# A change to a kernel

A Trainium2 kernel in raw Bass. Each change is traced through the code before it is run; then its result is given, and at the end why.

## The inputs

From the reference program:

~~~python
D_MODEL = 1024
BATCH = 1
SEQ = 1024
DEPTH = 2
DEC_BATCH = 8
DEC_SEQ = 1
PAST_LEN = 2048
PAGE_SIZE = 128
N_MIXERS = 2
N_ATTN_LAYERS = (DEPTH + 1) // 2
N_CONV_LAYERS = DEPTH // 2
N_HEADS = 16
HEAD_DIM = D_MODEL // N_HEADS
CONV_WIDTH = 3
D_FF = -(-8 * D_MODEL // (3 * 256)) * 256
Q_BLOCK = 128
RMS_EPS = 1e-6
FORGET_BIAS_INIT = 3.0
NEG_INF = -1e30
kernel_name = "fox_shortconv_hybrid_step"
_drawn_inputs = setup_inputs
def setup_inputs(seed: int = 0) -> dict:
    key = jax.random.key(seed)
    ks = jax.random.split(key, 24)
    n_pages = PAST_LEN // PAGE_SIZE
    n_used = DEC_BATCH * n_pages
    n_pool = n_used + (n_used + 3) // 4
    f32 = jnp.float32
    nrm = lambda k, shape, scale: jax.random.normal(k, shape, f32) * scale
    page_table = jax.random.permutation(ks[6], n_pool)[:n_used].reshape(DEC_BATCH, n_pages).astype(jnp.int32)
    return {
        "x_prompt": nrm(ks[0], (BATCH, SEQ, D_MODEL), 1.0),
        "x_sample": nrm(ks[1], (DEC_BATCH, DEC_SEQ, D_MODEL), 1.0),
        "cache_k": nrm(ks[2], (N_ATTN_LAYERS, n_pool, PAGE_SIZE, N_HEADS, HEAD_DIM), 1.0),
        "cache_v": nrm(ks[3], (N_ATTN_LAYERS, n_pool, PAGE_SIZE, N_HEADS, HEAD_DIM), 1.0),
        "cache_logf": jax.nn.log_sigmoid(FORGET_BIAS_INIT + nrm(ks[4], (N_ATTN_LAYERS, n_pool, PAGE_SIZE, N_HEADS), 1.0)),
        "state_conv": nrm(ks[5], (N_CONV_LAYERS, DEC_BATCH, CONV_WIDTH - 1, D_MODEL), 1.0),
        "page_table": page_table,
        "norm_mix": 1.0 + nrm(ks[7], (DEPTH, D_MODEL), 0.02),
        "norm_ffn": 1.0 + nrm(ks[8], (DEPTH, D_MODEL), 0.02),
        "w_ffn_in": nrm(ks[9], (DEPTH, D_MODEL, 2 * D_FF), D_MODEL ** -0.5),
        "w_ffn_out": nrm(ks[10], (DEPTH, D_FF, D_MODEL), D_FF ** -0.5),
        "norm_final": 1.0 + nrm(ks[11], (D_MODEL,), 0.02),
        "attn_w_qkvf": nrm(ks[12], (N_ATTN_LAYERS, D_MODEL, 3 * D_MODEL + N_HEADS), D_MODEL ** -0.5),
        "attn_b_f": FORGET_BIAS_INIT + nrm(ks[13], (N_ATTN_LAYERS, N_HEADS), 0.1),
        "attn_w_o": nrm(ks[14], (N_ATTN_LAYERS, D_MODEL, D_MODEL), D_MODEL ** -0.5),
        "conv_w_in": nrm(ks[15], (N_CONV_LAYERS, D_MODEL, 3 * D_MODEL), D_MODEL ** -0.5),
        "conv_kernel": nrm(ks[16], (N_CONV_LAYERS, CONV_WIDTH, D_MODEL), CONV_WIDTH ** -0.5),
        "conv_w_out": nrm(ks[17], (N_CONV_LAYERS, D_MODEL, D_MODEL), D_MODEL ** -0.5),
    }
def setup_inputs(seed=0):
    import zlib
    import numpy as np
    out = dict(_drawn_inputs(seed))
    spreads = {}
    factors = {}
    for name, (base, spread) in spreads.items():
        noise = np.random.default_rng([zlib.crc32(name.encode()), seed]).standard_normal(out[name].shape)
        drawn = base * np.exp(spread * noise) if base else spread * noise
        out[name] = __import__('jax').numpy.asarray(drawn.astype(out[name].dtype))
    for name, factor in factors.items():
        out[name] = (out[name] * factor).astype(out[name].dtype)
    return out
~~~

## The kernel

This version passes the check below. Parts that the changes do not touch are left out, as marked.

~~~python
from contextlib import ExitStack, contextmanager
import concourse.bass as bass
from concourse import mybir
F32 = mybir.dt.float32
F32R = mybir.dt.float32r
BF16 = mybir.dt.bfloat16
I32 = mybir.dt.int32
ALU = mybir.AluOpType
ACT = mybir.ActivationFunctionType
X_AXIS = mybir.AxisListType.X
P = 128
NEG_INF = -1e30
# ... lines 13 to 37 left out
):
    _, S, D = x_prompt.shape
    NSEQ = x_sample.shape[0]
    _, POOL, PAGE, H, DH = cache_k.shape
    NPG = page_table.shape[1]
    DFF = w_ffn_out.shape[1]
    T = S + NSEQ
    KT = D // P
    TT = S // P
    NB = 3
    TB = T // NB
    BANK = 512
    NPAIR = H // 2
    QS = DH ** -0.5
    NPAGES = NSEQ * NPG
    KSLOT, VSLOT = 3, 3
    HID = DFF // P
    CHUNKS = [6, 6, 5, 5]
    UNITS = [(7, 0), (7, 1), (6, 0), (6, 1), (5, 0), (5, 1), (4, 0), (4, 1), (3, 0), (2, 0), (1, 0), (0, 0)]
# ... lines 57 to 69 stand in the diff
    assert DH * 2 == P and NPG == 16 and NPAGES == P and sum(CHUNKS) == HID
    x_tok = x_prompt.rearrange("o (t p) d -> p (o t) d", p=P)
    x_smp = x_sample.rearrange("b o d -> (b o) d")
    k_pages = cache_k.rearrange("l g p h d -> (l g) p (h d)")
    v_pages = cache_v.rearrange("l g p h d -> (l g) p (h d)")
    logf_pages = cache_logf.rearrange("l g p h -> (l g) (p h)")
    w_qkvf = attn_w_qkvf.rearrange("l k n -> (l k) n")
    w_o = attn_w_o.rearrange("l k n -> (l k) n")
    w_cin = conv_w_in.rearrange("l k n -> (l k) n")
    w_cout = conv_w_out.rearrange("l k n -> (l k) n")
    w_in = [w_ffn_in[l, :, :] for l in range(2)]
# ... lines 81 to 89 left out
    with ctx:
# ... lines 91 to 112 left out
        ones = sb("ones", [P, P], F32)
# ... lines 114 to 117 left out
        s_bias = sb("s_bias", [P, H, NPAGES], F32, att)
# ... lines 119 to 129 left out
        pages_sb = sb("pages_sb", [1, NPAGES], I32, att)
        with ExitStack() as front:
# ... lines 132 to 141 left out
            lf = sb("lf", [P, PAGE * H], F32, front)
            lc = sb("lc", [P, PAGE * H], F32, front)
# ... lines 144 to 156 left out
            tot = sb("tot", [P, H], F32, front)
            mask_f = sb("mask_f", [P, P], F32, front)
        with ExitStack() as loop:
            vpage = sb("vpage", [P, VSLOT, D], F32, loop)
            kpage = sb("kpage", [P, KSLOT, D], F32, loop)
            q_bc = sb("q_bc", [P, D], F32, loop)
            s_raw = sb("s_raw", [P, NPG, H], F32, loop)
# ... lines 164 to 183 left out
            z = sb("z", [P, NPG + 1, H], F32, loop)
            ps = sb("ps", [P, NPG + 1, H], F32, loop)
# ... lines 186 to 219 left out
        lf_in = sem("lf_in")
# ... lines 221 to 251 left out
        lgt = sem("lgt")
        ncd = sem("ncd")
        q4d = [sem(f"q4d{r}") for r in range(3)]
# ... lines 255 to 261 left out
        lct = sem("lct")
# ... lines 263 to 297 left out
        kin = [sem(f"kin{n}") for n in range(KSLOT)]
        vin = [sem(f"vin{n}") for n in range(VSLOT)]
# ... lines 300 to 349 left out
        def phase(i, n):
            return (NSLOT * i + n - BASE) // PACE, (NSLOT * i + n - BASE) % PACE
# ... lines 352 to 355 left out
        def _(sp):
# ... lines 357 to 379 left out
            def load_q(n):
                if n > 0:
                    sp.wait_ge(w_lod[w_slot(n - 1)], w_count(n - 1))
                sp.dma_start(raw[0][:, :, :], w_tile(w_qkvf, 0, KT, n % 3 * D + n // 3 * P)).then_inc(w_raw[0], 16)
            def load_p(m):
                if m >= VSLOT:
                    sp.wait_ge(vfr, m - VSLOT + 1)
                sp.dma_start(vpage[:, m % VSLOT, :], w_qkvf[m % KT * P:(m % KT + 1) * P, m // KT * D:(m // KT + 1) * D])\
                  .then_inc(vin[m % VSLOT], 16)
            def page_id(n):
                return sp.value_load(pages_sb[0:1, bass.ds(n, 1)], min_val=0, max_val=POOL - 1)
            def load_k(n):
                if n >= KSLOT:
                    sp.wait_ge(kfr, n - KSLOT + 1)
                src = k_pages[bass.ds(page_id(n), 1), :, :].rearrange("a p n -> p (a n)")
                sp.dma_start(kpage[:, n % KSLOT, :], src).then_inc(kin[n % KSLOT], 16)
            def load_v(n):
                m = NPROJ + n
                sp.wait_ge(vfr, m - VSLOT + 1)
                src = v_pages[bass.ds(page_id(n), 1), :, :].rearrange("a p n -> p (a n)")
                sp.dma_start(vpage[:, m % VSLOT, :], src).then_inc(vin[m % VSLOT], 16)
            def load_query(b):
                if b > 0:
                    sp.wait_ge(kml, NPG * b)
                sp.dma_start(q_bc[:, :], q_spill[b:b + 1, :].to_broadcast([P, D])).then_inc(qbi, 16)
            load_q(0)
            sp.wait_ge(rsm, 1)
            sp.wait_ge(hst, 1)
            load_p(0)
            sp.wait_ge(vec_t, 1)
            load_p(1)
            load_p(2)
            for m in range(VSLOT, KT):
                load_p(m)
# ... lines 414 to 419 stand in the diff
            for g in range(KSLOT):
                load_k(g)
            sp.wait_ge(q4d[0], 1)
            for j in range(4):
                sp.dma_start(q_spill[:, 256 * j:256 * (j + 1)], qkv4[0][32 * j:32 * j + NSEQ, :]).then_inc(qsp, 16)
# ... lines 425 to 441 stand in the diff
                    sp.dma_start(dst[:, 256 * j:256 * (j + 1)], qkv4[r][32 * j:32 * j + NSEQ, :]).then_inc(out0, 16)
            def pair(i):
                for n in range(NSLOT):
                    if n == 1 and i < LAST:
                        load_q(3 * i + 5)
                    if n == 5 and i < LAST - 1:
                        load_q(3 * i + 6)
                    if n == 10 and i < LAST - 1:
                        load_q(3 * i + 7)
                    if i == LAST and n == 0:
                        wl[0].value = w_count(3 * NPAIR - 1) - 1
# ... lines 453 to 460 left out
                    if r == PACE - 1 and 1 <= b + 2 < NSEQ:
                        load_query(b + 2)
                    for g in range(NPAGES - KSLOT):
                        if KEY_AT[g] == slot:
                            load_k(g + KSLOT)
                    for m in range(NPROJ + NPAGES - VSLOT):
                        if VAL_AT[m] == slot:
                            if m + VSLOT < NPROJ:
                                load_p(m + VSLOT)
                            else:
                                load_v(m + VSLOT - NPROJ)
# ... lines 472 to 493 left out
            def ffn_loads(l):
                h0 = 0
                for n in CHUNKS:
                    with counted_loop(sp, 0, n, {wl[0]: 1, wl[1]: 1}) as j:
                        load_w(0, w_tile(w_in[l], 0, KT, j * P + h0 * P))
                        load_w(1, w_tile(w_in[l], 0, KT, j * P + (h0 * P + DFF)))
                    out_loads(w_out[l], h0 * P, n)
                    h0 += n
# ... lines 502 to 517 left out
        def _(gp):
# ... lines 519 to 521 left out
            def then(ins):
                ins.then_inc(po, 1)
                gp.wait_ge(po, steps.up())
            gp.memset(xs4[:, :], 0.0).then_inc(x_z, 1)
            gp.memset(eps[:, :], RMS_EPS)
            then(gp.memset(ones[:, :], 1.0))
            gp.affine_select(out=ident[:, :], in_=ones[:, :], compare_op=ALU.is_equal, fill=0.0, base=0,
                             pattern=[[-1, P]], channel_multiplier=1).then_inc(cst, 1)
            then(gp.memset(mask_f[:, :], 0.0))
            gp.affine_select(out=mask_f[:, :], in_=mask_f[:, :], compare_op=ALU.is_ge, fill=NEG_INF, base=0,
                             pattern=[[-1, P]], channel_multiplier=1).then_inc(cst, 1)
            then(gp.affine_select(out=suffix[:, :], in_=ones[:, :], compare_op=ALU.is_ge, fill=0.0, base=0,
                                  pattern=[[-1, P]], channel_multiplier=1))
            then(gp.affine_select(out=suffix[:, :], in_=suffix[:, :], compare_op=ALU.is_ge, fill=0.0, base=NPG - 1,
                                  pattern=[[NPG, NSEQ], [0, NPG]], channel_multiplier=-1))
            then(gp.affine_select(out=owner[:, :], in_=ones[0:NSEQ, :], compare_op=ALU.is_ge, fill=0.0, base=0,
                                  pattern=[[1, P]], channel_multiplier=-NPG))
            gp.affine_select(out=owner[:, :], in_=owner[:, :], compare_op=ALU.is_ge, fill=0.0, base=NPG - 1,
                             pattern=[[-1, P]], channel_multiplier=NPG).then_inc(cst, 1)
            then(gp.memset(sel_id[:, :], 0.0))
            for q in range(4):
                ins = gp.affine_select(out=sel_id[:, :], in_=sel_id[:, :], compare_op=ALU.not_equal, fill=1.0,
                                       base=-32 * q, pattern=[[-1, H]], channel_multiplier=1)
                if q < 3:
                    then(ins)
# ... lines 547 to 555 left out
            gp.tensor_scalar(negd[:, :], sel_id[:, 0:NSEQ], -1.0, -NEG_INF, ALU.add, ALU.mult).then_inc(mfd, 1)
            then(gp.memset(w_lo[0][:, :, :].bitcast(F32), 0.0))
# ... lines 558 to 560 left out
            gp.indirect_dma_start(out=lf[:, :], out_offset=None, in_=logf_pages,
                                  in_offset=bass.IndirectOffsetOnAxis(ap=page_col[:, 0:1], axis=0)).then_inc(lf_in, 16)
# ... lines 563 to 569 left out
            def add_squares(total, tile, first=False):
# ... lines 571 to 573 left out
                gp.tensor_tensor(total, total, tile, ALU.add).then_inc(sqa, 1)
# ... lines 575 to 582 left out
            def multiply(n):
                gp.wait_ge(kin[n % KSLOT], 16 * (n // KSLOT + 1))
                if n % NPG == 0:
                    gp.wait_ge(qbi, 16 * (n // NPG + 1))
                gp.tensor_tensor(kpage[:, n % KSLOT, :], kpage[:, n % KSLOT, :], q_bc[:, :], ALU.mult).then_inc(kml, 1)
# ... lines 588 to 590 left out
            def v_rows(i):
                gp.wait_ge(tkl, 2 * i + 2)
                gp.wait_ge(ktd, 16 * (i + 1))
                gp.tensor_tensor(tok[:, :, :].rearrange("p t (h d) -> p t h d", d=DH),
                                 v_pack[:, :, :, 0, :].bitcast(F32), v_pack[:, :, :, 1, :].bitcast(F32),
                                 ALU.add).then_inc(vtk, 1)
# ... lines 597 to 600 left out
            def sample_scores(b):
                gp.wait_ge(kfr, NPG * (b + 1))
                if b > 0:
                    gp.wait_ge(sa6, b)
                bias = s_bias[:, :, b * NPG:(b + 1) * NPG].rearrange("p h g -> p g h")
                gp.tensor_tensor(z[:, 0:NPG, :], s_raw[:, :, :], bias, ALU.add).then_inc(zad, 1)
            def multiply_for(slot):
                for n in range(NPAGES):
                    if KEY_AT[n] == slot:
                        multiply(n)
            multiply(0)
            low_q(2)
            multiply(1)
            low_query(0)
            multiply(2)
# ... lines 616 to 621 stand in the diff
                    slot = NSLOT * i + n
                    b, r = phase(i, n)
                    if n == 3:
                        v_rows(i)
                    if n == 1 and i < LAST:
                        low_q(3 * i + 4)
                    if n == 5 and i < LAST:
                        low_q(3 * i + 5)
                    if n == 10 and i < LAST - 1:
                        low_q(3 * i + 6)
                    if n == 13 and i < LAST:
                        low_keys(i + 1)
# ... lines 634 to 644 stand in the diff
                        gp.tensor_tensor(stile[:, :, :], stile[:, :, :],
                                         negd[:, :].unsqueeze(2).to_broadcast([P, NSEQ, H // 4]), ALU.add).then_inc(sn3, 1)
                    multiply_for(slot + 1)
            for i in range(NPAIR):
                pair(i)
            wh[0].value, wh[1].value = w_count(3 * NPAIR - 1), w_count(3 * NPAIR - 2)
            sq.value = sums.value = KT
            low(0)
            low(1)
            z3 = t2[:, 0:T]
            rsc = Count(rs)
            def out_lows(last=False, final=False):
# ... lines 657 to 662 left out
                if final:
                    gp.wait_ge(rs, rsc.up())
                    then(gp.memset(z3, 0.0))
# ... lines 666 to 698 left out
        def _(act):
# ... lines 700 to 703 left out
            def then(ins):
                ins.then_inc(ac, 1)
                act.wait_ge(ac, steps.up())
# ... lines 707 to 713 left out
            then(act.activation(junk[:, :], xs4[:, :], ACT.Square, accum_out=rstd4[:, 0:1]))
# ... lines 715 to 770 left out
            then(act.activation(et[:, :], zt[:, :], ACT.Abs))
# ... lines 772 to 819 left out
            def select(i):
                for h in range(2):
                    r = slice(h * DH, (h + 1) * DH)
                    ins = act.activation(sel[h][r, :], ones[r, :], ACT.Copy, scale=sel_id[r, 2 * i + h:2 * i + h + 1])
# ... lines 824 to 827 left out
            def sample_row(b):
                if b == 0:
                    act.wait_ge(sn4, 1)
                act.activation(z[:, NPG:NPG + 1, :], s_new[:, b:b + 1, :], ACT.Copy).then_inc(zrow, 1)
# ... lines 832 to 871 left out
            act.wait_ge(lgt, 2)
# ... lines 873 to 877 left out
            def sample_new():
                act.wait_ge(sn3, 1)
                for j in range(4):
                    r = slice(32 * j, 32 * (j + 1))
                    ins = act.activation(s_new[r, :, HQ * j:HQ * (j + 1)], stile[r, :, :], ACT.Copy)
                ins.then_inc(sn4, 1)
            def pair(i):
# ... lines 885 to 906 left out
                if i > 0:
                    store_output(i - 1, 0)
                sample(1)
                exponentials(i, 2)
                normalise(i, 7)
                sample(2)
                if not more:
                    high(0)
                exponentials(i, 3)
                total(i, 6)
                sample(3)
# ... lines 918 to 923 stand in the diff
                high_turned(i, 0)
                total(i, 5)
                store_values(i)
                sample(5)
                exponentials(i, 6)
                high_turned(i, 1)
                normalise(i, 5)
                sample(6)
                exponentials(i, 7)
                high_turned(i, 2)
                total(i, 4)
                sample(7)
                exponentials(i, 8)
                high_turned(i, 3)
                normalise(i, 4)
                sample(8)
                exponentials(i, 9)
                output_halves(i, 3)
# ... lines 942 to 949 stand in the diff
                    high(1)
                exponentials(i, 10)
                store_output(i, 3)
                high_turned(i, 5)
                normalise(i, 2)
                sample(10)
                exponentials(i, 11)
                high_turned(i, 6)
                normalise(i, 1)
                sample(11)
                if more:
# ... lines 961 to 1066 left out
        def _(pe):
# ... lines 1068 to 1104 left out
                for t in range(TT):
                    ins = pe.transpose(PS[:, base + t * P:base + (t + 1) * P], xtok[:, t, k * P:(k + 1) * P], ident[:, :])
                ins.then_inc(ftr, 1)
            def gate_step(k):
                pe.wait_ge(alo, k + 1)
                for n, (w, x) in enumerate(((w_hi[0], a_hi), (w_hi[0], a_lo), (w_lo[0], a_hi))):
                    for b in range(2):
                        ins = pe.matmul(bank(6 + b), w[:, k, :], x[:, k, b * BANK:(b + 1) * BANK],
                                        start=k == 0 and n == 0, stop=k == KT - 1 and n == 2)
                if k == KT - 1:
                    ins.then_inc(mm[0], 1)
# ... lines 1116 to 1128 stand in the diff
                                    vpage[:, m % VSLOT, 256 * j:256 * (j + 1)], start=k == 0, stop=k == KT - 1)
                ins.then_inc(vfr, 1)
            turn_x(0)
            turn_x(1)
            pe.wait_ge(wf_in, 16)
            pe.wait_ge(hsd, 1)
            for k in range(KT):
                ins = pe.matmul(PS[0:NSEQ, 0:H], hs[:, k, :], wf[:, k, :], start=k == 0, stop=k == KT - 1)
            pe.wait_ge(vec_d, 1)
# ... lines 1138 to 1146 stand in the diff
                proj_page(m)
            wlo[0].up()
            sq = Count(sqa)
            def sum_squares(total):
                for _ in range(KT):
                    sq.up()
                pe.wait_ge(sqa, sq.value)
                pe.matmul(bank(6), ones[:, :], total[:, 0:BANK], start=True, stop=True)
                pe.matmul(bank(7), ones[:, :], total[:, BANK:S], start=True, stop=True)
                pe.matmul(PS[:, RS_TAIL:RS_TAIL + NSEQ], ones[:, :], total[:, S:T], start=True, stop=True)\
                  .then_inc(rs, 1)
# ... lines 1158 to 1162 left out
            def sample_max(b):
# ... lines 1164 to 1166 left out
                else:
                    pe.wait_ge(q4d[2], 1)
                pe.transpose(PS[0:H, 7 * BANK + S_MAX:7 * BANK + S_MAX + P], zmax[:, :], ident[:, :]).then_inc(sa2, 1)
            def sample_spread(b):
                pe.wait_ge(sa3, b + 1)
                pe.matmul(bank(7, S_SPREAD, S_SPREAD + H), ones[0:H, :], mdiag[:, :], start=True, stop=True)\
                  .then_inc(sa4, 1)
            def sample_sum(b):
                pe.wait_ge(sa7, b + 1)
                for j in range(4):
                    ins = pe.matmul(quadrant(j, S_SUM, S_SUM + 1), psum_s[:, HQ * j:HQ * (j + 1)], ones[:, 0:1],
                                    start=True, stop=True)
                ins.then_inc(sa8, 1)
            def value_page(b, g):
                n = NPROJ + b * NPG + g
                if g == 0:
                    pe.wait_ge(sa6, b + 1)
                pe.wait_ge(vin[n % VSLOT], 16 * (n // VSLOT + 1))
                page_product(g, vpage[:, n % VSLOT, :])
# ... lines 1186 to 1190 left out
            def value_new():
                for j in range(4):
                    pe.matmul(quadrant(j, S_OUT, S_OUT + 256), ps[:, NPG, HQ * j:HQ * (j + 1)],
                              qkv4[2][:, :], start=False, stop=True)
            def sample_turn(b):
                pe.wait_ge(so1, b + 1)
                for c in range(2):
                    ins = pe.transpose(bank(7, S_OUT + c * P, S_OUT + (c + 1) * P), o_rows[:, c * P:(c + 1) * P],
                                       ident[:, :])
                ins.then_inc(so2, 1)
# ... lines 1201 to 1276 left out
            def pair(i):
# ... lines 1278 to 1283 left out
                for n in range(NSLOT):
# ... lines 1285 to 1301 left out
                            fill(1)
                        rest -= 3
                    b, r = phase(i, n)
                    if r == 0 and b > 0:
                        sample_turn(b - 1)
                    if r == 3 and b >= 0:
                        sample_spread(b)
                    if n > TURN:
                        values(i, n - TURN - 1)
                    if n >= TURN:
                        turn_block(i, n - TURN)
# ... lines 1313 to 1319 stand in the diff
                            else:
                                value_page((m - NPROJ) // NPG, (m - NPROJ) % NPG)
                    if r == PACE - 1 and b >= 0:
                        value_new()
                        sample_sum(b)
            def project(n, a, k0=0, k1=KT):
                for k in range(k0, k1):
                    projection(n, a, k)
            def turn_pages(g):
                if g == 0:
                    pe.wait_ge(lcb, 1)
# ... lines 1331 to 1333 left out
                for h in range(4 * g, 4 * g + 4):
                    ins = pe.transpose(bank(4 + g % 2, h % 4 * P, (h % 4 + 1) * P),
                                       lf[:, :].rearrange("p (r h) -> p r h", h=H)[:, :, h], ident[:, :])
                ins.then_inc(lbt, 1)
            project(0, 0, 0, 4)
            pe.wait_ge(gzc, 1)
            for t in range(TT):
                ins = pe.transpose(bank(0, P + t * H, P + (t + 1) * H), gz[:, t * P:(t + 1) * P], ident[0:H, 0:H])
            ins.then_inc(ztt, 1)
            project(0, 0, 4, 8)
            pe.wait_ge(dgd, 1)
            for n in range(2):
                ins = pe.matmul(bank(4 + n), ones[:, :], diag[:, 4 * n:4 * n + 4, :].rearrange("p t c -> p (t c)"),
# ... lines 1347 to 1357 stand in the diff
              .then_inc(lco, 1)
            project(1, 1)
            turn_pages(0)
            turn_pages(1)
            project(2, 0)
# ... lines 1363 to 1370 stand in the diff
            def out_product(kts, fresh=False):
                open_product(0, fresh)
                product_steps(0, b_hi, b_lo, range(kts - 1), kts, bl)
                open_product(1, fresh)
                product_steps(1, b_hi, b_lo, range(2), kts)
                product_steps(0, b_hi, b_lo, [kts - 1], kts, bl)
                product_steps(1, b_hi, b_lo, range(2, kts), kts)
                with counted_loop(pe, 1, KT // 2, {wlo[0]: 1, wlo[1]: 1, evd[0]: 1, evd[1]: 1}) as i:
                    product(0, b_hi, b_lo, kts)
                    product(1, b_hi, b_lo, kts)
            def next_norm():
# ... lines 1382 to 1389 left out
            def final_product(kts):
# ... lines 1391 to 1415 left out
                for t in range(TT):
                    pe.matmul(bank(3, t, t + 1), t2[:, t * P:(t + 1) * P], ones[:, 0:1], start=True, stop=True)
                pe.matmul(PS[0:NSEQ, 3 * BANK + TT:3 * BANK + TT + 1], t2[:, S:T], ones[:, 0:1], start=True, stop=True)\
# ... lines 1419 to 1450 left out
        def _(dve):
            steps = Count(dv)
            def then(ins):
                ins.then_inc(dv, 1)
                dve.wait_ge(dv, steps.up())
            done = [Count(mm[s]) for s in range(2)]
            ah, rqc, rrc = ctr(ahi, rq, rr)
            def low_normed(m, x, norm):
# ... lines 1459 to 1465 left out
                dve.scalar_tensor_tensor(out=out, in0=x, scalar=g, in1=hi.bitcast(F32), op0=ALU.mult,
# ... lines 1467 to 1472 left out
            def read_out(s, out, scale=1.0):
                dve.wait_ge(mm[s], done[s].up())
                return dve.scalar_tensor_tensor(out=blocks(out), in0=group(s), scalar=scale, in1=blocks(rinv[:, :]),
                                                op0=ALU.mult, op1=ALU.mult)
# ... lines 1477 to 1480 left out
            dve.tensor_copy(ident_b[:, :], ident[:, :])
            dve.tensor_copy(mask_b[:, :], mask_f[:, :])
            dve.memset(bank(1), 1.0).then_inc(b7d, 1)
            dve.wait_ge(hst, 1)
            dve.tensor_copy(xsr[:, :, :].rearrange("p k b -> p (k b)"),
                            PS[:, 7 * BANK:7 * BANK + KT * NSEQ]).then_inc(xsd, 1)
            dve.wait_ge(rsm, 1)
            dve.reciprocal(rstd4[:, 0:1], rstd4[:, 1:2]).then_inc(rs4, 1)
            dve.wait_ge(vec_d, 1)
            dve.wait_ge(xsd, 1)
# ... lines 1491 to 1496 stand in the diff
                    if m >= 3:
                        dve.wait_ge(xsp[m % 3], 16 * (m // 3))
                        dve.wait_ge(alo, m - 2)
                    base = (2 + 2 * (m % 2)) * BANK
                    dve.tensor_copy(xf[m % 3][:, :], PS[:, base:base + S]).then_inc(fev, 1)
                if m > 0:
                    dve.wait_ge(fev, m)
                    dve.wait_ge(ahi, ah.up())
# ... lines 1505 to 1518 stand in the diff
            dve.wait_ge(r8d, 1)
            dve.tensor_tensor(zt[:, 0:TT * H].rearrange("p (t h) -> p t h", h=H),
                              bank(0, P, P + TT * H).rearrange("p (t h) -> p t h", h=H),
                              rstd8[:, :].unsqueeze(2).to_broadcast([P, TT, H]), ALU.mult)
            then(dve.tensor_scalar(zt[0:NSEQ, TT * H:(TT + 1) * H], bank(0, 0, H)[0:NSEQ], rstd4[0:NSEQ, 0:1], None, ALU.mult))
            z3v = zt[:, :].rearrange("p (t h) -> p t h", h=H)
            dve.tensor_tensor(z3v, z3v, bf_bc[:, :].unsqueeze(1).to_broadcast([P, TT + 1, H]), ALU.add).then_inc(zzd, 1)
            dve.wait_ge(rs, 1)
            dve.tensor_copy(rinv[:, 0:S], PS[:, 4 * BANK:6 * BANK]).then_inc(rvd, 1)
            dve.wait_ge(fa, 1)
            dve.tensor_scalar(wt[:, :], et[:, :], 1.0, None, ALU.add).then_inc(wtd, 1)
            def evacuate(n, a):
# ... lines 1531 to 1544 left out
                dve.scalar_tensor_tensor(out=dst[:, x], in0=bank(2 + a), scalar=QS if r == 0 else 1.0, in1=rinv[:, x],
                                         op0=ALU.mult, op1=ALU.mult).then_inc(eva, 1)
            def key_page(n):
                dve.wait_ge(kml, n + 1)
                dve.tensor_reduce(s_raw[:, n % NPG, :], kpage[:, n % KSLOT, :].rearrange("p (h d) -> p h d", d=DH),
                                  X_AXIS, ALU.add).then_inc(kfr, 1)
# ... lines 1551 to 1558 left out
            def sample_shift(b):
                dve.wait_ge(sa4, b + 1)
                dve.tensor_tensor(z[:, :, :], z[:, :, :], bank(7, S_SPREAD, S_SPREAD + H).unsqueeze(1).to_broadcast([P, NPG + 1, H]),
                                  ALU.subtract).then_inc(sa5, 1)
            def sample_sums(b):
                dve.wait_ge(sa6, b + 1)
                dve.tensor_reduce(psum_s[:, :], ps[:, :, :].rearrange("p g h -> p h g"), X_AXIS, ALU.add).then_inc(sa7, 1)
            def sample_scale(b):
                dve.wait_ge(sa8, b + 1)
                then(dve.reciprocal(rl[:, :], bank(7, S_SUM, S_SUM + 1)))
                dve.tensor_scalar(o_rows[:, :], bank(7, S_OUT, S_OUT + 256), rl[:, 0:1], None, ALU.mult).then_inc(so1, 1)
            def sample_output(b):
                dve.wait_ge(so2, b + 1)
                for c in range(2):
                    for e in range(2):
                        r = slice(e * DH, (e + 1) * DH)
                        src = bank(7, S_OUT + c * P, S_OUT + (c + 1) * P).rearrange("p (j n) -> p j n", n=32)
                        dst = o_smp[:, :, b:b + 1].rearrange("p (j c) b -> p j (c b)", c=2)
                        ins = dve.tensor_copy(dst[r, :, c:c + 1], src[r, :, 2 * c + e:2 * c + e + 1])
                ins.then_inc(sa9, 1)
            def maxima(i, n):
# ... lines 1580 to 1586 left out
                if c == 1:
                    then(ins)
# ... lines 1589 to 1600 left out
            def output_sums(i, jj):
# ... lines 1602 to 1605 left out
                for h in range(2):
                    r = slice(h * DH, (h + 1) * DH)
                    dve.tensor_tensor(o_part[j % 2][r, :], bank(6, 256 * h, 256 * (h + 1))[r], o_tmp[r, :], ALU.add)\
# ... lines 1609 to 1620 left out
            dve.wait_ge(fa, 2)
            then(dve.tensor_scalar(wt[:, :], wt[:, :], 1.0, None, ALU.subtract))
            then(dve.tensor_scalar(mt[:, :], wt[:, :], 0.0, None, ALU.is_equal))
            then(dve.tensor_tensor(wt[:, :], wt[:, :], mt[:, :], ALU.add))
            then(dve.reciprocal(wt[:, :], wt[:, :]))
            then(dve.tensor_tensor(wt[:, :], wt[:, :], et[:, :], ALU.mult))
            then(dve.tensor_tensor(wt[:, :], wt[:, :], nt[:, :], ALU.mult))
            then(dve.tensor_tensor(et[:, :], et[:, :], mt[:, :], ALU.mult))
            then(dve.tensor_tensor(wt[:, :], wt[:, :], et[:, :], ALU.add))
            dve.scalar_tensor_tensor(out=lt[:, :], in0=zt[:, :], scalar=0.0, in1=wt[:, :], op0=ALU.min, op1=ALU.subtract)\
               .then_inc(ltd, 1)
# ... lines 1632 to 1650 stand in the diff
            then(dve.tensor_copy(tot[:, :], bank(0, 32, 32 + H)))
            dve.tensor_tensor(lf[:, :].rearrange("p (r h) -> p r h", h=H),
                              tot[:, :].unsqueeze(1).to_broadcast([P, PAGE, H]),
                              lc[:, :].rearrange("p (r h) -> p r h", h=H), ALU.subtract).then_inc(lcb, 1)
            evacuate(1, 1)
            key_page(1)
            for n in range(2):
                dve.wait_ge(lbt, n + 1)
                dve.tensor_copy(s_bias[:, 4 * n:4 * n + 4, :].rearrange("p h g -> p (h g)"), bank(4 + n % 2)).then_inc(lbe, 1)
            key_page(2)
            evacuate(2, 0)
            for n in range(2, 4):
                dve.wait_ge(lbt, n + 1)
# ... lines 1664 to 1669 stand in the diff
                    b, r = phase(i, n)
                    if r == 0 and b > 0:
                        sample_output(b - 1)
                    if 0 <= b < NSEQ:
                        if r == 1:
                            sample_tops(b)
                        if r == 2:
                            sample_maxima(b)
                        if r == 3:
                            sample_shift(b)
                        if r == 4:
                            sample_sums(b)
# ... lines 1682 to 1694 stand in the diff
                    if r == PACE - 1 and b >= 0:
                        sample_scale(b)
                maxima(i, 0)
                keys(0)
                if i > 0:
                    output_sums(i - 1, 0)
                low_values(i)
                scale(0)
                maxima(i, 1)
                keys(1)
                scale(1)
# ... lines 1706 to 1762 left out
                scale(12)
                keys(13)
                low_turned(i, 8)
                scale(13)
                keys(14)
                output_sums(i, 1)
                low_turned(i, 9)
                scale(14)
                if more:
                    evacuate(3 * i + 5, 0)
                if more:
# ... lines 1774 to 1779 stand in the diff
            bh = Count(bhi)
            dve.wait_ge(sa9, NSEQ)
            for m in range(KT + 1):
                if m < KT:
                    if m >= 4:
                        dve.wait_ge(blo, m - 3)
                    dve.wait_ge(oin[m % 4], 16 * (m // 4 + 1))
                    dve.tensor_copy((t0, t1, t2, t3)[m % 4][:, S:T], o_smp[:, m, :]).then_inc(oas, 1)
                if m > 0:
                    dve.wait_ge(oas, m)
                    dve.wait_ge(bhi, bh.up())
# ... lines 1791 to 1798 left out
            def final_adds():
                g = NORMS["final"]
                for m in range(KT):
                    s = m % 2
                    dve.wait_ge(mm[s], done[s].up())
                    dve.tensor_tensor(blocks(x_res[:, m, :]), group(s), blocks(x_res[:, m, :]), ALU.add).then_inc(ev[s], 1)
# ... lines 1805 to 1807 left out
                    dve.tensor_scalar((t0, t1)[m % 2][:, :], x_res[:, m, :], vecs[:, m, g:g + 1], None, ALU.mult)\
                       .then_inc(yt, 1)
                dve.tensor_tensor(smp_g[:, :, :], x_res[:, :, S:T], vecs[:, :, g:g + 1].to_broadcast([P, KT, NSEQ]),
                                  ALU.mult).then_inc(ysm, 1)
# ... lines 1812 to 1816 left out
                for t in range(0, TT, 2):
                    dve.tensor_scalar(y_tok[:, t, :], y_tok[:, t, :], r_col[:, t:t + 1], None, ALU.mult).then_inc(yrv, 1)
                dve.tensor_scalar(y_smp[:, :], PS[0:NSEQ, 0:D], r_col[0:NSEQ, TT:TT + 1], None, ALU.mult).then_inc(yrv, 1)
            def out_adds(norm=None):
# ... lines 1821 to 1823 left out
                with counted_loop(dve, 0, KT // 2, per) as i:
                    for s in range(2):
                        x = tile(x_res, 2 * i + s)
                        dve.wait_ge(mm[s], done[s].up())
                        dve.tensor_tensor(blocks(x), group(s), blocks(x), ALU.add).then_inc(ev[s], 1)
# ... lines 1829 to 1835 left out
            def ffn(norm):
                for c, n in enumerate(CHUNKS):
                    with counted_loop(dve, 0, n, {done[0]: 1, done[1]: 1, evc[0]: 1, evc[1]: 1, sl: 1, prc: 1,
# ... lines 1839 to 1845 left out
                        dve.tensor_tensor(t1[:, :], t1[:, :], t0[:, :], ALU.mult).then_inc(prd, 1)
# ... lines 1847 to 1854 left out
            then(dve.memset(t2[:, 0:2], 0.0))
            bh.value = bh.value + HID
            with counted_loop(dve, 0, KT // 2, {done[0]: 3, done[1]: 3, evc[0]: 3, evc[1]: 3, prc: 2, bh: 2, bl: 2,
                                                steps: 2 * 6}) as i:
                for m in range(2):
# ... lines 1860 to 1870 left out
                    then(dve.tensor_tensor(t2[:, 2:T + 2], t2[:, 2:T + 2], t1[:, :], ALU.mult))
                    dve.tensor_copy(conv_rows[:, bass.ds(f, 1), :].rearrange("p a r -> p (a r)"), t2[:, S:T + 2])\
                       .then_inc(cvt, 1)
                    then(dve.tensor_scalar(t3[:, :], t2[:, 2:T + 2], vec(TAP + 2), None, ALU.mult))
                    then(dve.scalar_tensor_tensor(out=t3[:, 0:S], in0=t2[:, 1:S + 1], scalar=vec(TAP + 1),
                                                  in1=t3[:, 0:S], op0=ALU.mult, op1=ALU.add))
                    then(dve.scalar_tensor_tensor(out=t3[:, 0:S], in0=t2[:, 0:S], scalar=vec(TAP),
                                                  in1=t3[:, 0:S], op0=ALU.mult, op1=ALU.add))
                    for j in (1, 0):
                        prev = vec(PREV, 24).rearrange("p (b j) -> p b j", j=2)[:, :, j]
                        then(dve.scalar_tensor_tensor(out=t3[:, S:T], in0=prev, scalar=vec(TAP + j),
                                                      in1=t3[:, S:T], op0=ALU.mult, op1=ALU.add))
                    dve.tensor_tensor(t3[:, :], t3[:, :], t0[:, :], ALU.mult).then_inc(prd, 1)
# ... lines 1884 to 1892 left out
def kernel(**inputs):
# ... lines 1894 to 1905 left out
    lc, _, w1, _ = inputs["state_conv"].shape
    outs = [(b, s, d), (db, ds, d), (la, b, s, h, dh), (la, b, s, h, dh), (la, b, s, h),
            (la, db, ds, h, dh), (la, db, ds, h, dh), (la, db, ds, h), (lc, b, w1, d), (lc, db, w1, d)]
# ... lines 1909 to 1913 left out
~~~

## The check

Each version is built for the chip and then run in the instruction-level simulator with its race detector on. The run must end, and the outputs must be finite and agree with the reference within bounds. A version can fail by a data race, a semaphore race, a deadlock, NaN or inf, wrong values, a read of memory that it has not written, or a refusal by the build. The simulator fills memory that was never written with NaN and refuses most reads of bytes that still belong to an earlier tile.

## Change 1, to the kernel above

~~~diff
--- before.py
+++ after.py
@@ -57,13 +57,14 @@
     BLOCKS = [(3, 0), (3, 1), (3, 2), (3, 3), (2, 0), (2, 1), (2, 2), (1, 0), (1, 1), (0, 0)]
     NSLOT, NUNIT, NBLK, TURN = 15, 12, 10, 5
     FILL = [4, 5, 5, 5, 5, 2, 2, 2, 2, 2, 2, 2, 3, 3, 4]
-    BASE, PACE = 14, 13
-    KEYS = [1, 2, 2, 3, 4, 5, 5, 6, 7, 8, 8, 9, 10, 11, 11, 12]
-    VALS = [4, 5, 5, 6, 6, 7, 7, 8, 8, 9, 9, 10, 10, 11, 11, 12]
-    FRONT_KEYS = 4
-    KEY_AT = [-1] * FRONT_KEYS + list(range(NPG - FRONT_KEYS)) + [BASE + PACE * (b - 1) + g for b in range(1, NSEQ) for g in KEYS]
+    BASE, PACE = 8, 14
+    KEYS = [2, 2, 3, 4, 4, 5, 6, 6, 7, 8, 8, 9, 10, 10, 11, 12]
+    VALS = [4, 5, 5, 6, 7, 7, 8, 8, 9, 9, 10, 11, 11, 12, 12, 13]
+    FRONT_KEYS = 6
+    KEY_AT = [-1] * FRONT_KEYS + [0, 0, 1, 2, 2, 3, 4, 4, 5, 6]
+    KEY_AT += [BASE + PACE * (b - 1) + g for b in range(1, NSEQ) for g in KEYS]
     NPROJ = 3 * KT
-    VAL_AT = [-1] * KT + [0, 0, 1, 2, 2, 3, 4, 4] + [6, 7, 7, 8, 9, 9, 10, 10]
+    VAL_AT = [-1] * (2 * KT) + [0, 1, 2, 3, 4, 5, 6, 7]
     VAL_AT += [BASE + PACE * b + g for b in range(NSEQ) for g in VALS]
     LAST_OF = {3: 3, 2: 6, 1: 8, 0: 9}
     assert TB * NB == T and TB <= BANK and PAGE == P and NPAIR == NSEQ == KT == TT == 8
@@ -414,6 +415,8 @@
             sp.wait_ge(xsd, 1)
             sp.dma_start(x_spill.rearrange("k p t -> p k t")[:, :, S:T], xsr[:, :, :]).then_inc(xss, 16)
             load_q(1)
+            for m in range(KT, KT + VSLOT):
+                load_p(m)
             sp.wait_ge(misc_in, 48)
             sp.wait_ge(ftr, KT)
             sp.wait_ge(sqr, 8)
@@ -425,17 +428,20 @@
             sp.wait_ge(qsp, 64)
             load_query(0)
             load_q(2)
+            for m in range(KT + VSLOT, 2 * KT):
+                load_p(m)
+            load_q(3)
+            for m in range(2 * KT, 2 * KT + VSLOT):
+                load_p(m)
+            for g in range(KSLOT, KSLOT + 3):
+                load_k(g)
             sp.wait_ge(ltd, 1)
             sp.dma_start(logf_prompt.rearrange("l o (t p) h -> p (l o t) h", p=P),
                          lt[:, 0:TT * H].rearrange("p (t h) -> p t h", h=H)).then_inc(out0, 16)
             sp.dma_start(logf_sample.rearrange("l b o h -> (l b o) h"), lt[0:NSEQ, TT * H:(TT + 1) * H]).then_inc(out0, 16)
-            for m in range(KT, KT + VSLOT):
-                load_p(m)
-            load_k(3)
-            load_q(3)
-            for g in range(KSLOT + 1, KSLOT + FRONT_KEYS):
+            load_q(4)
+            for g in range(KSLOT + 3, KSLOT + FRONT_KEYS):
                 load_k(g)
-            load_q(4)
             def store_sample(r, dst):
                 sp.wait_ge(q4d[r], 1)
                 for j in range(4):
@@ -616,6 +622,8 @@
             multiply(3)
             low_keys(0)
             low_q(3)
+            multiply(4)
+            multiply(5)
             multiply_for(0)
             def pair(i):
                 for n in range(NSLOT):
@@ -634,11 +642,11 @@
                         low_query(i + 1)
                     if r == 0 and 0 <= b < NSEQ:
                         sample_scores(b)
-                    if i == 0 and n == 6:
+                    if i == 0 and n == 1:
                         gp.wait_ge(q4d[0], 1)
                         gp.wait_ge(q4d[1], 1)
                         gp.tensor_tensor(o_rows[:, :], qkv4[0][:, :], qkv4[1][:, :], ALU.mult).then_inc(sn1, 1)
-                    if i == 0 and n == 8:
+                    if i == 0 and n == 3:
                         gp.wait_ge(sn2, 1)
                         then(gp.tensor_tensor(stile[:, :, :], snew4[:, :].unsqueeze(1).to_broadcast([P, NSEQ, H // 4]),
                                               sel_id[:, 0:NSEQ].unsqueeze(2).to_broadcast([P, NSEQ, H // 4]), ALU.mult))
@@ -918,6 +926,8 @@
                 exponentials(i, 4)
                 normalise(i, 6)
                 sample(4)
+                if i == 0:
+                    sample_new()
                 if more:
                     high_q(3 * i + 5)
                 exponentials(i, 5)
@@ -942,8 +952,6 @@
                 high_turned(i, 4)
                 normalise(i, 3)
                 sample(9)
-                if i == 0:
-                    sample_new()
                 if i < LAST - 1:
                     high_q(3 * i + 6)
                 if not more:
@@ -1116,13 +1124,13 @@
             def quadrant(j, a, b, n=7):
                 return PS[32 * j:32 * j + HQ, n * BANK + a:n * BANK + b]
             def proj_page(m):
-                n, k = (1 if m < KT else 7), m % KT
+                n, k = (1 if m < 2 * KT else 7), m % KT
                 if m == 0:
                     pe.wait_ge(hsd, 1)
                 if m == KT:
+                    pe.wait_ge(q4d[0], 1)
+                if m == 2 * KT:
                     pe.wait_ge(b7d, 2)
-                if m == 2 * KT:
-                    pe.wait_ge(q4d[1], 1)
                 pe.wait_ge(vin[m % VSLOT], 16 * (m // VSLOT + 1))
                 for j in range(4):
                     ins = pe.matmul(PS[32 * j:32 * j + NSEQ, n * BANK:n * BANK + 256], hs[:, k, :],
@@ -1138,9 +1146,9 @@
             pe.wait_ge(w_lod[0], 1)
             pe.wait_ge(b7d, 1)
             for k in range(KT):
-                gate_step(k)
                 if k + 2 < KT:
                     turn_x(k + 2)
+                gate_step(k)
                 if k >= 3:
                     proj_page(k - 3)
             for m in range(5, KT):
@@ -1313,7 +1321,7 @@
                     fill(rest)
                     if r == 1 and 0 <= b < NSEQ:
                         sample_max(b)
-                    for m in range(KT, NPROJ + NPAGES):
+                    for m in range(2 * KT, NPROJ + NPAGES):
                         if VAL_AT[m] == NSLOT * i + n:
                             if m < NPROJ:
                                 proj_page(m)
@@ -1347,11 +1355,15 @@
                                 start=True, stop=True)
             ins.then_inc(rs, 1)
             project(0, 1)
+            for m in range(KT, KT + 4):
+                proj_page(m)
             pe.wait_ge(ltd, 1)
             for t in range(TT):
                 ins = pe.transpose(PS[0:H, 6 * BANK + t * P:6 * BANK + (t + 1) * P], lt[:, t * H:(t + 1) * H], ident[:, :])
             ins.then_inc(lgt, 1)
             project(1, 0)
+            for m in range(KT + 4, 2 * KT):
+                proj_page(m)
             pe.wait_ge(lct, 1)
             pe.matmul(bank(0, 32, 32 + H), suffix[:, :], tot[:, :], start=True, stop=False)
             pe.matmul(bank(0, 32, 32 + H), owner[:, :], lt[0:NSEQ, TT * H:(TT + 1) * H], start=False, stop=True)\
@@ -1363,8 +1375,10 @@
             turn_pages(2)
             turn_pages(3)
             project(2, 1)
+            pe.wait_ge(q4d[1], 1)
             for i in range(NPAIR):
                 pair(i)
+            sample_turn(NSEQ - 1)
             values(LAST, NBLK - 1)
             wlo[0].value, wlo[1].value = w_count(3 * NPAIR - 1), w_count(3 * NPAIR - 2)
             bl = Count(blo)
@@ -1491,6 +1505,13 @@
             dve.tensor_tensor(hs[:, :, :], xsr[:, :, :],
                               vecs[:, :, NORMS["mix0"]:NORMS["mix0"] + 1].to_broadcast([P, KT, NSEQ]), ALU.mult).then_inc(hsd, 1)
             g = NORMS["mix0"]
+            lf3 = lf[:, :].rearrange("p (r h) -> p h r", h=H)
+            lc3 = lc[:, :].rearrange("p (r h) -> p h r", h=H)
+            def gate_sums(h0, h1):
+                dve.wait_ge(lf_in, 16)
+                for h in range(h0, h1):
+                    ins = dve.tensor_tensor_scan(lc3[:, h, :], ones[:, 0:PAGE], lf3[:, h, :], 0.0, ALU.mult, ALU.add)
+                return ins
             for m in range(KT + 1):
                 if m < KT:
                     dve.wait_ge(ftr, m + 1)
@@ -1505,14 +1526,18 @@
                     dve.scalar_tensor_tensor(out=a_lo[:, m - 1, 0:S], in0=xf[(m - 1) % 3][:, :], scalar=vecs[:, m - 1, g:g + 1],
                                              in1=a_hi[:, m - 1, 0:S].bitcast(F32), op0=ALU.mult, op1=ALU.subtract)\
                        .then_inc(alo, 1)
+                if 5 <= m < KT:
+                    gate_sums(2 * m - 10, 2 * m - 8)
             def project_sample(r):
                 dve.wait_ge(vfr, KT * (r + 1))
                 dve.wait_ge(rs4, 1)
-                n = 1 if r == 0 else 7
+                n = 1 if r < 2 else 7
                 dve.tensor_scalar(qkv4[r][:, :], bank(n, 0, 256), rstd4[:, 0:1], QS if r == 0 else 1.0, ALU.mult, ALU.mult)\
                    .then_inc(q4d[r], 1)
             dve.wait_ge(ssd, 1)
             dve.reciprocal(rstd8[:, :], rstd8[:, :]).then_inc(r8d, 1)
+            then(gate_sums(6, H))
+            dve.tensor_copy(tot[:, :], lc[:, (PAGE - 1) * H:PAGE * H]).then_inc(lct, 1)
             project_sample(0)
             dve.wait_ge(ztt, 1)
             dve.wait_ge(misc_in, 48)
@@ -1632,19 +1657,14 @@
             evacuate(0, 1)
             dve.wait_ge(lgt, 1)
             dve.tensor_tensor_scan(cum[:, :], gone[:, :], PS[0:H, 6 * BANK:8 * BANK], 0.0, ALU.mult, ALU.add).then_inc(lgt, 1)
-            dve.wait_ge(lf_in, 16)
-            lf3 = lf[:, :].rearrange("p (r h) -> p h r", h=H)
-            lc3 = lc[:, :].rearrange("p (r h) -> p h r", h=H)
-            for h in range(H):
-                ins = dve.tensor_tensor_scan(lc3[:, h, :], ones[:, 0:PAGE], lf3[:, h, :], 0.0, ALU.mult, ALU.add)
-            then(ins)
-            dve.tensor_copy(tot[:, :], lc[:, (PAGE - 1) * H:PAGE * H]).then_inc(lct, 1)
+            dve.wait_ge(lgt, 2)
             dve.memset(bank(7), 1.0).then_inc(b7d, 1)
             dve.wait_ge(ncd, 2)
             for q in range(2):
                 dve.scalar_tensor_tensor(out=negcum[32 + 64 * q:32 + 64 * q + H, :], in0=cum[:, :], scalar=-1.0,
                                          in1=negcum[0:H, :].bitcast(F32), op0=ALU.mult, op1=ALU.subtract).then_inc(ncd, 1)
             evacuate(1, 0)
+            project_sample(1)
             key_page(0)
             dve.wait_ge(lco, 1)
             dve.wait_ge(lct, 1)
@@ -1664,6 +1684,8 @@
                 dve.tensor_copy(s_bias[:, 4 * n:4 * n + 4, :].rearrange("p h g -> p (h g)"), bank(4 + n % 2)).then_inc(lbe, 1)
             key_page(3)
             evacuate(2, 1)
+            key_page(4)
+            key_page(5)
             def pair(i):
                 more = i < LAST
                 def keys(n):
@@ -1682,13 +1704,11 @@
                     for g in range(NPAGES):
                         if KEY_AT[g] == NSLOT * i + n:
                             key_page(g)
-                    if i == 0 and n == 5:
-                        project_sample(1)
-                    if i == 0 and n == 7:
+                    if i == 0 and n == 2:
                         dve.wait_ge(sn1, 1)
                         dve.tensor_reduce(snew4[:, :], o_rows[:, :].rearrange("p (h d) -> p h d", d=DH), X_AXIS, ALU.add)\
                            .then_inc(sn2, 1)
-                    if i == 0 and n == 12:
+                    if i == 0 and n == 9:
                         project_sample(2)
                 def scale(n):
                     b, r = phase(i, n)
@@ -1774,6 +1794,7 @@
                     evacuate(3 * i + 5, 1)
             for i in range(NPAIR):
                 pair(i)
+            sample_output(NSEQ - 1)
             output_sums(LAST, 0)
             evc = [Count(ev[s]) for s in range(2)]
             done[0].value, done[1].value = w_count(3 * NPAIR - 1), w_count(3 * NPAIR - 2)
~~~

### Trace

1. Hunks in order.
- Constants: BASE 14→8, PACE 13→14, new KEYS, VALS, FRONT_KEYS, KEY_AT and VAL_AT.
- SP: pages 8..10 loaded after `load_q(1)`; pages 11..18 and keys 3..5 before the `ltd` stores; `load_q(4)` and keys 6..8 after them.
- GpSimd: `multiply(4)` and `multiply(5)` up front; sn1 at n=1, sn3 work at n=3.
- ScalarE: `sample_new` after `sample(4)`.
- PE: pages 8..15 in bank 1; `turn_x(k+2)` before `gate_step(k)`; pages 8..15 hoisted; `q4d[1]` wait; `sample_turn(7)` at the end.
- DVE: page sums (`lf`, `lc`, `tot`) hoisted; `project_sample(1)` on bank 1 in front; own wait on `lgt`; keys 4 and 5; sn2 at n=2; `project_sample(2)` at n=9; `sample_output(7)` at the end.

2. Tables. KEY_AT starts with 6 + 10 = 16 entries; KEYS and VALS have 16 each; VAL_AT starts with 16 + 8 = 24 = NPROJ. The last value slot is 8 + 98 + 13 = 119, and the loop has 120 slots. Slot 119 gives b = 111 // 14 = 7, r = 13, so `value_new`, `sample_sum(7)` and `sample_scale(7)` run. Does b=8 with r=0 occur? No. The turn and output of b=7 would be missing, and the two new calls after the loops supply them. `dve.wait_ge(sa9, NSEQ)` gets its eighth increment.

3. SP coverage. Front pages are 0..7, 8..10, 11..15, 16..18. In the loop VAL_AT[16]=0 loads 19, VAL_AT[20]=4 loads 23, VAL_AT[21]=5 calls `load_v(0)`. Nothing is skipped or repeated. Front keys are 0..2, 3..5, 6..8; KEY_AT[6]=0 loads key 9.

4. Can SP block too early? `load_p(10)` waits vfr 8. The unchanged `load_p(7)` already waited vfr 5, whose page 4 follows `gate_step(7)`; pages 5..7 then need only vin. `load_p(11)` waits vfr 9, page 8, which PE issues after `project(0, 1)`; its load is already out. `load_p(15)` waits vfr 13, page 12, after `project(1, 0)`. That needs tile 1, already loaded, and the DVE evacuation of tile 0. `load_q(3)` needs tile 2 lowered, which follows `multiply(0)`; key 0, query 0 and tile 2 were all issued before. `load_p(18)` waits vfr 16, page 15. No cycle.

5. Keys in front. `load_k(3)` waits kfr 1. DVE reaches `key_page(0)` after `project_sample(1)`, which waits vfr 16; PE reaches page 15 before `lct`, and `lct` is now raised earlier. `load_k(5)` waits kfr 3: `key_page(2)` follows lbt 2 from `turn_pages(1)`, which needs `lcb`, set before it. `load_q(4)` waits for `low_q(3)`, which precedes `multiply(4)` on GpSimd and needs tile 3, already issued. `load_k(8)` waits kfr 6, the new `key_page(5)`. This closes.

6. Bank 1. Page 8 has start=True on bank 1 while DVE may read page group 0. `if m == KT: pe.wait_ge(q4d[0], 1)` holds PE until that read has completed. `project_sample(1)` waits vfr 16, and PE waits `q4d[1]` before the pairs. Does `bank(1)` have written bytes on all 128 partitions? The initial `dve.memset(bank(1), 1.0)` covers the rows that the matmuls do not. The printed PE work in between uses banks 0 and 2 to 7.

7. Bank 7. The scan reads banks 6 and 7 and raises lgt to 2; `dve.wait_ge(lgt, 2)` orders the memset after it. The Trainium skill warns that the DVE drain does not make a same-engine read-after-write safe; for this write after a read the wait is a proper fence. Page 16 waits b7d 2 in slot 0. Page 23 is slot 7, `project_sample(2)` waits vfr 24 at slot 9, and `sample_max(0)` at slot 9 carries `pe.wait_ge(q4d[2], 1)`. DVE issues `project_sample(2)` before `sample_maxima(0)` at slot 10, so there is no cycle.

8. Page sums. `lf` is covered by `dve.wait_ge(lf_in, 16)`. Iterations m=5, 6, 7 do heads 0..5, and `then(gate_sums(6, H))` does 6..15 and waits before `tot`. `lct` rises once. `tot` is rewritten only after `lco`, which follows PE's read. Could `lf_in` depend on this DVE loop? The gather is issued before `add_squares`; the lines just before it are left out, and no printed line makes it depend on `alo`.

9. `turn_x(k + 2)` now precedes `gate_step(k)`. It reuses banks 2 and 3 or 4 and 5 of block k. The old order added an `alo` wait of k+1. Does `turn_x` itself wait for the evacuation? The head of the helper is left out, so this remains a residual risk. For progress, fev k+1 needs only ftr k+1 and DVE's own earlier work, so there is no deadlock.

10. New-token chain: GpSimd slot 1 waits q4d[0] and q4d[1], both raised in front; DVE slot 2 waits sn1; GpSimd slot 3 waits sn2; ScalarE waits sn3 after `sample(4)`. `v_rows(0)` comes before the slot-3 work. Its `tkl` and `ktd` producers are left out. `store_values` sits shortly after the new wait, with only `high_q`, `exponentials(i, 5)`, `high_turned(i, 0)` and `total(i, 5)` between. No printed dependency puts a producer there. DVE slot 2 also needs keys 9 and 10, whose multiplies end GpSimd slot 1, and `load_k(10)` needs kfr 8, set at DVE slot 0. Closed on the printed lines.

11. Steady samples. For b=0, key 15 is consumed at slot 6 and scores start at slot 8. `load_query(1)` falls at slot 7 and waits kml 16, whose multiply is issued in slot 5. Key 16 is multiplied in slot 9, after `sample_scores(0)` in slot 8, so `s_raw` is not overwritten before the scores read it. For a middle b the last key is r=12, the query load r=13, scores r=0 and the first new key r=2. The last group ends at kfr 128. Values start at r=4, behind `sa6`.

12. Tail. `sample_turn(7)` waits so1 8 from DVE's `scale(14)`; DVE then waits so2 8 before `output_sums(LAST, 0)`, and PE issues `values(LAST, NBLK - 1)` after the turn. No cycle. Inputs of the output product with the sample columns come after `dve.wait_ge(sa9, NSEQ)`.

13. Weighing. The riskiest printed access is the second group's start in bank 1, closed by `pe.wait_ge(q4d[0], 1)`. What remains are unseen waits: in `turn_x` (a race if absent) and in the `tkl` chain (a hang). The early write of `qkv4[1]` also depends on an unprinted allocation. No printed line fails, so the forecast is a pass.

Verdict before the run: it passes the check (chance of passing: 77 in 100).

### Result

The version passed the check. It also gave the right result on a Trainium2 chip.

## Why change 1 passed

A near version deadlocked:

~~~text
DeadlockException: Deadlock detected!
simulate(): machine quiescent with 13 timeline(s) still parked — deadlock:
  The program has branches, so an instruction said to be still to come may never run.
  Core 0: PE is stuck at I-13209 (EventSemaphore, just before kernel.py:1092): sa9 (Sem225) is 7 and must be >= 8. Everything found on this core that adds to it has run; DVE I-20054 (TensorCopy, kernel.py:1601) is the last in program order.
  Core 0: PL is stuck at I-5048 (EventSemaphore, just before kernel.py:673): sa9 (Sem225) is 7 and must be >= 8. Everything found on this core that adds to it has run; DVE I-20054 (TensorCopy, kernel.py:1601) is the last in program order.
[cut]
~~~

From that version to this one:

~~~diff
--- before.py
+++ after.py
@@ -1379,4 +1379,5 @@
             for i in range(NPAIR):
                 pair(i)
+            sample_turn(NSEQ - 1)
             values(LAST, NBLK - 1)
             wlo[0].value, wlo[1].value = w_count(3 * NPAIR - 1), w_count(3 * NPAIR - 2)
@@ -1794,4 +1795,5 @@
             for i in range(NPAIR):
                 pair(i)
+            sample_output(NSEQ - 1)
             output_sums(LAST, 0)
             evc = [Count(ev[s]) for s in range(2)]
~~~

The riskiest place is the end of the last sample. A sample's turn and output copy run at `r == 0` of the next phase, so sample 7 needs phase b=8. Under the old constants b=8 starts at slot 14 + 13·8 = 118, inside the 120 slots (0..119). Under the new ones it starts at 8 + 14·8 = 120, one slot too late. In the loops `sample_turn(b - 1)` and `sample_output(b - 1)` then stop at sample 6.

`sample_turn(NSEQ - 1)` on PE and `sample_output(NSEQ - 1)` on DVE, placed after the pair loops, supply the eighth. The first waits so1 8, which `sample_scale(7)` gives in slot 119. The second waits so2 8 and raises sa9 to 8, which `dve.wait_ge(sa9, NSEQ)` demands.

The near version lacks exactly these two calls. Its message has PE and PL stuck where `sa9 (Sem225) is 7 and must be >= 8`, with every increment it found already run. Seven outputs for b=1..7 give 7. The rule comes from the code: for each wait count, increments that add up to at least that count must be issued. The chip result of the passing version is given; the near version on a chip was not run.

The trace in hindsight. The forecast was right. Steps 2 and 12 decided it: slot 119 is b=7, r=13, no b=8 begins, and the two added calls provide sa9's eighth increment.

Step 9 is false in "fev k+1 needs only ftr k+1 and DVE's own earlier work". The DVE loop also holds `dve.wait_ge(xsp[m % 3], 16 * (m // 3))`, whose count in steps of 16 is that of a DMA, and `dve.wait_ge(ahi, ah.up())`, which no printed DVE line raises. From m=5 on, `gate_sums` adds `dve.wait_ge(lf_in, 16)`, which the gather raises. The wait `dve.wait_ge(alo, m - 2)` is no exception, since DVE raises `alo` itself.

Steps 8, 9 and 10 left doubts on left-out lines (the order before the `lf` gather, the waits in `turn_x`, the `tkl` and `ktd` producers), and step 13 left one on the allocation of `qkv4[1]`. The pass settles these for the simulator; the chip run shows only a right result there.

To carry over. When start slot and pace of a software pipeline change, compute the slot of the last item's trailing stage (here 8 + 14·8 = 120 against 120 slots), and check that a call after the loop on every engine involved covers whatever falls outside.
